# A change to a kernel

A Trainium2 kernel in raw Bass. Each change is traced through the code before it is run; then its result is given, and at the end why.

## The inputs

From the reference program:

~~~python
D_MODEL = 1024
BATCH = 1
SEQ = 512
DEPTH = 1
CHUNK = 64
Q_BLOCK = 128
HEAD_DIM = 64
H_FOX = 8
H_CHK = 8
W_FOX = H_FOX * HEAD_DIM
W_CHK = H_CHK * HEAD_DIM
LEFT_CHUNKS = 8
MAX_REL = 128
N_REL = 2 * MAX_REL + 1
N_BRANCH = 2
D_FF = 4 * D_MODEL
EPS = 1e-6
NEG = -1e30
N_IN = 3 * W_FOX + H_FOX + 3 * W_CHK + N_BRANCH * D_MODEL
SPLITS = tuple(np.cumsum([W_FOX, W_FOX, W_FOX, H_FOX, W_CHK, W_CHK, W_CHK]).tolist())
DEPTH_2 = 2
N_EVEN = (DEPTH_2 + 1) // 2
N_ODD = DEPTH_2 // 2
DN_ALPHA = (2.0 * DEPTH_2) ** 0.25
DN_BETA = (8.0 * DEPTH_2) ** -0.25
LN_EPS = 1e-5
RMS_EPS = 1e-6
GLA_HEADS = 4
GLA_DK = 64
GLA_DV = 128
GLA_GATE_RANK = 16
GLA_TAU = 16.0
GLA_QK = GLA_HEADS * GLA_DK
GLA_V = GLA_HEADS * GLA_DV
GLA_SPLITS = (GLA_QK, GLA_QK, GLA_V, GLA_V, GLA_GATE_RANK)
GLA_IN = sum(GLA_SPLITS)
GLA_OFFSETS = tuple(int(o) for o in np.cumsum(GLA_SPLITS)[:-1])
RW_HEADS = 8
RW_N = 64
RW_W = RW_HEADS * RW_N
RW_DECAY_RANK = 64
RW_A_RANK = 64
RW_GATE_RANK = 160
def setup_inputs(seed=0):
    out = dict(first_inputs(seed))
    for name, value in second_inputs(seed + 1).items():
        if name != "x":
            out[name + "_2"] = value
    return out
def setup_inputs(seed=0):
    import zlib
    import numpy as np
    out = dict(_drawn_inputs(seed))
    spreads = {}
    factors = {'norm1': 7.732,
     'norm2': 3.188,
     'gla_gate_b_2': 7.721,
     'gla_norm_g_2': 8.0,
     'rwkv_w2_2': 2.979,
     'rwkv_a0_2': 8.0,
     'rwkv_k_k_2': 8.0,
     'rwkv_k_a_2': 8.0,
     'rwkv_r_k_2': 3.261,
     'rwkv_ln_g_2': 8.0,
     'rwkv_ln_b_2': 8.0,
     'mla_q_norm_g_2': 8.0,
     'mla_w_q_b_2': 3.131,
     'mla_kv_norm_g_2': 8.0}
    for name, (base, spread) in spreads.items():
        noise = np.random.default_rng([zlib.crc32(name.encode()), seed]).standard_normal(out[name].shape)
        drawn = base * np.exp(spread * noise) if base else spread * noise
        out[name] = __import__('jax').numpy.asarray(drawn.astype(out[name].dtype))
    for name, factor in factors.items():
        out[name] = (out[name] * factor).astype(out[name].dtype)
    return out
~~~

## The kernel

This version passes the check below. Parts that the changes do not touch are left out, as marked.

~~~python
import math
from contextlib import ExitStack
import numpy as np
import concourse.bass as bass
from concourse import mybir
F32 = mybir.dt.float32
F32R = mybir.dt.float32r
BF16 = mybir.dt.bfloat16
I32 = mybir.dt.int32
ACT = mybir.ActivationFunctionType
ALU = mybir.AluOpType
AX = mybir.AxisListType
# ... lines 13 to 16 left out
NT = T // P
# ... lines 18 to 22 left out
RNCH = T // RC
# ... lines 24 to 37 left out
    def __init__(self, eng, signal, before=0):
        self.eng, self.counter, self.before, self.n = eng, signal, before, 0
# ... lines 40 to 43 left out
class Core:
# ... lines 45 to 55 left out
    def sig(self, name):
        if name not in self.counters:
            self.counters[name] = Signal(self.ctx.enter_context(self.nc.semaphore(name)))
        return self.counters[name]
    def ended(self, **counts):
        for name, n in counts.items():
# ... lines 62 to 71 left out
def constants(core, A):
    nc, ctx = core.nc, core.ctx
    core.x = core.sb(ctx, "x", [P, KD, T])
    core.ident = core.sb(ctx, "ident", [P, P])
    core.ones = core.sb(ctx, "ones", [P, 32])
    core.mean_ones = core.sb(ctx, "mean_ones", [P, P])
    core.head_ones = core.sb(ctx, "head_ones", [P, P])
    core.centre = core.sb(ctx, "centre", [P, P])
    core.head_ident = core.sb(ctx, "head_ident", [P, HD])
    core.chunk_mask = core.sb(ctx, "chunk_mask", [P, P], BF16)
    core.tri = core.sb(ctx, "tri", [P, 2, P])
    core.in_chunk = core.sb(ctx, "in_chunk", [P, CPT, HD])
    core.scan_keep = core.sb(ctx, "scan_keep", [P, T])
    core.pick_pair_head = core.sb(ctx, "pick_pair_head", [P, 4, P])
    core.of_own_half = core.sb(ctx, "of_own_half", [P, HD])
# ... lines 87 to 97 left out
    places, at = [], 0
    for name, src in vectors:
# ... lines 100 to 102 left out
        places.append((name, src, at, n))
        at += n
    core.places, core.row_tiles = places, -(-at // P)
    core.vec = core.sb(ctx, "vec", [P, core.row_tiles * P])
    core.v = {name: core.vec[:, at:at + n] for name, _, at, n in places}
# ... lines 108 to 143 left out
    core.AH = core.sb(ctx, "act_hi", [P, KD, T], F32R)
    core.AL = core.sb(ctx, "act_lo", [P, KD, T], F32R)
class Span:
    def __init__(self, signal, n):
        self.sem, self.before = signal.sem, signal.base
        signal.base += n
    def at(self, n):
        return self.sem, n + self.before
# ... lines 152 to 165 left out
        self.pair, self.which = pair, which
# ... lines 167 to 195 left out
        load.before, self.users[room] = self.users.get(room), load
# ... lines 197 to 321 left out
EDGE = 4
# ... lines 323 to 328 left out
class Gemm:
    BANKS, FEW = 6, 2
    def __init__(self, core, ctx, jobs, norms=(), first_parts=9, slots=5, few_banks=None, bank=None, given=0, few_first=None,
                 pair=None, ahead=None, home=None):
        self.core, self.ctx, self.weights, self.jobs, self.early = core, ctx, core.weights, jobs, first_parts
# ... lines 334 to 346 left out
        while n < len(tiles):
            behind = next((name for name in norms if starts[name] == n + EDGE), None)
            ahead = next((name for name in norms if starts[name] == n), None)
            if behind or ahead:
                self.edges[behind or ahead, "tail" if behind else "head"] = len(self.subs)
                for h in range(2):
                    for i in range(EDGE):
                        group = 1 if behind else (EDGE, 2)[h] if i == 0 else 0 if i < (EDGE, 2)[h] else 1
# ... lines 355 to 363 left out
        few, before = False, {}
# ... lines 365 to 594 left out
    def __init__(self, core, g, jobs, norm, high_at, low_at, sums_at, made_at, extra, extra_free, splits, free=None,
                 high_free=None):
        self.core, self.g, self.w, self.norm, self.splits, self.free = core, g, core.weights, norm, splits, free
# ... lines 598 to 618 left out
        core, half, w = self.core, T // 2, self.w
# ... lines 620 to 639 left out
        before = None
# ... lines 641 to 724 left out
        for k, after in enumerate(self.splits):
# ... lines 726 to 764 left out
        for k, after in enumerate(self.splits):
# ... lines 766 to 826 left out
class Shift(Hook):
# ... lines 828 to 833 left out
    def vector_after(self, e, n):
        if n == self.behind:
# ... lines 836 to 843 left out
    def __init__(self, core, alpha=1.0, x_ready=always):
# ... lines 845 to 875 left out
class SevenRelu(ReluSquared):
    DVE_STEPS, DVE_TAKES = (0, 0), (0, 1)
    def __init__(self, core, tiles, *places):
        super().__init__(*places)
# ... lines 880 to 993 left out
    def __init__(self, core, src, high, low, after=(-1,) * KD):
        self.src, self.high, self.low, self.after = src, high, low, after
# ... lines 996 to 998 left out
        for k, after in enumerate(self.after):
# ... lines 1000 to 1002 left out
        for k, after in enumerate(self.after):
# ... lines 1004 to 1013 left out
        self.tile, self.func, self.after = tile, func, after
        self.done = Span(core.sig("through"), len(after))
    def scalar_after(self, e, n):
        for k, after in enumerate(self.after):
# ... lines 1018 to 1023 left out
        self.k, self.cols, self.h, self.after, self.before = k, cols, h, after, before
class Norm(Hook):
    RING, LATE_SQUARES, POOL_LOWS = T * 4, False, (1, 3, 5)
    def __init__(self, core, src, n, squares, high=None, low=None, in_place=True, g=None, b=None, eps=0.0, features=D,
                 spans=HALVES, level=(-1, -1), root=(0, 0), scale=(-1, -1), ready=None, readers=(), lane=0, free=None, free_bank=None):
        self.core, self.src, self.n, self.high, self.low, self.in_place = core, src, n, high, low, in_place
# ... lines 1030 to 1047 left out
        place = 0
        for i, q in enumerate(squares):
            q.n, width = i, q.cols.stop - q.cols.start
            place = -(-place // width) * width
            q.at = place % self.RING
            place += width
# ... lines 1054 to 1188 left out
class LayerNorm(Norm):
    LATE_SQUARES, POOL_LOWS = True, (1, 3)
    def __init__(self, core, mean=(0, 0), centre=(-1, -1), **kinds):
# ... lines 1192 to 1197 left out
    def gpsimd(self, e):
# ... lines 1199 to 1205 left out
        for h, span in enumerate(HALVES):
            for i in range(EDGE - 1):
                e.wait_ge(*self.ready(EDGE + i, h))
                e.wait_ge(*self.totalled.at(EDGE - 1 + h * (EDGE - 1) + i))
                e.tensor_tensor(total[:, span], total[:, span], self.src(EDGE + i)[:, span], ALU.add)\
# ... lines 1211 to 1236 left out
    def tensor(self, e, a, b):
        for h, span in enumerate(HALVES):
            if a <= self.mean_before[h] < b:
                out = self.core.stat_bank[h][:, 0:T // 2]
                e.wait_ge(*self.totalled.at(self.totals[h]))
                e.matmul(out, self.core.mean_ones[:, :], self.core.norm_total[:, span], start=True, stop=False)
                e.wait_ge(*self.ready(self.n - 1, h))
                e.matmul(out, self.core.mean_ones[:, :], self.src(self.n - 1)[:, span], start=False, stop=True)\
# ... lines 1245 to 1258 left out
def norm_space(core, ctx, layer_norms=True, at=None, bank=None):
# ... lines 1260 to 1265 left out
    core.norm_squares = buffer("norm_squares", [P, Norm.RING])
    core.norm_stat = buffer("norm_stat", [P, 2, 3, P])
    if layer_norms:
        core.norm_total = buffer("norm_total", [P, T])
    else:
        core.norm_y = buffer("norm_y", [P, 4, T // 2])
    core.stat_bank = bank or [core.ps(ctx, f"norm_bank{n}", [P, T]) for n in range(2)]
# ... lines 1273 to 1276 left out
def behind(core, gemm, name, before, **kinds):
# ... lines 1278 to 1284 left out
def rms_between(core, g, name, before, g_vec, in_place):
    tail, head, a, b, kinds = behind(core, g, name, before, g=g_vec, in_place=in_place, eps=1e-6)
# ... lines 1287 to 1292 left out
def ln_between(core, g, name, before, layer, half):
    tail, head, a, b, kinds = behind(core, g, name, before, g=core.v[f"ln_g{layer}{half}"],
# ... lines 1295 to 1297 left out
    return LayerNorm(core, squares=squares, mean=(a + 1.5, head + 0.5), centre=(a, b), level=(a + 1, b),
                     root=(a + 4.0, head + 3.25), scale=([(b - 1, 0, 4, 2, 1), (b, 4, KD, 2, 0)], b), **kinds)
WINDOW = 2 * P
class Start(Hook):
    EARLY, LATE = (0, 1), (2, 3)
    def __init__(self, core, ctx, A, x_tok_at, scratch_at, bank):
        self.core, self.source, self.bank = core, A["x"][0].rearrange("(t p) d -> t p d", p=P), bank
# ... lines 1305 to 1313 left out
        self.loaded_g, self.loaded_rows = Span(core.sig("loaded_g"), 16), Span(core.sig("loaded_rows"), 16 * len(core.places))
# ... lines 1315 to 1328 left out
    def sync_first(self, e):
        core, weights = self.core, self.core.weights
# ... lines 1331 to 1336 left out
        for _, src, at, n in core.places:
# ... lines 1338 to 1340 left out
        core, g = self.core, self.gemm
# ... lines 1342 to 1346 left out
        core.n_ident = chain.n
# ... lines 1348 to 1350 left out
        core.n_masks = chain.n
    def tensor(self, e, a, b):
# ... lines 1353 to 1365 left out
        for place, t in enumerate(self.LATE, 1):
            if a <= place < b:
                self.turn(e, t)
        if a <= 3 < b:
            e.wait_ge(*self.kept_x.at(2 * NT))
            e.wait_ge(*self.loaded_rows.at(16 * len(self.core.places)))
# ... lines 1372 to 1452 left out
class PairAttention(Hook):
# ... lines 1454 to 1456 left out
    def __init__(self, core, bank, places, queries, keys, values, out, added, ready, before=None, apart=False, turn=2,
                 split=None):
        self.core, self.UNITS = core, len(places)
        self.PAIRS = self.UNITS // 8
        self.TURN, self.VALUES, self.OUT, self.RING = turn, turn + 1, turn + 2, turn + 1
        last, step = places[-1], places[-1] - places[-2]
        self.places = list(places) + [last + step * (n + 1) for n in range(self.OUT + 1)]
        self.queries, self.keys, self.values, self.out, self.added, self.ready = queries, keys, values, out, added, ready
        self.before, self.apart, self.split = before, apart, split
# ... lines 1466 to 1477 left out
    def steps_in(self, a, b):
        return [m for m in self.steps if a <= self.places[m] < b]
# ... lines 1480 to 1608 left out
def pair_attention_space(core, ctx, at=None):
# ... lines 1610 to 1614 left out
    core.pair_attention_space = ([tile[:, n, :] for tile in probs for n in range(tile.shape[1])], probs_T,
                                 core.sb(ctx, "far_min", [P, 4]), core.sb(ctx, "neg_max", [P, 4]), core.sb(ctx, "exp_sums", [P, 4]),
                                 core.sb(ctx, "inverse_sums", [P, 4]))
class WideMask(Hook):
    def __init__(self, core, ctx):
        self.core, self.tile = core, core.sb(ctx, "wide_mask", [P, T], BF16)
# ... lines 1621 to 1652 left out
class Forget(Hook):
    def __init__(self, core, ctx, fa, scratch_at, forget_bias, qs, ks):
        H = 8
        self.H, self.core, self.fa, self.qs, self.ks, self.forget_bias = H, core, fa, qs, ks, forget_bias
# ... lines 1657 to 1663 left out
    def place(self, g, n):
        self.g, self.n = g, n
    def wait(self, e):
        e.wait_ge(*self.row.at(16))
        e.wait_ge(*self.ones.at(1))
    def vector_after(self, e, n):
        z, steps = self.z[:, :], self.steps
        if n == self.n:
            e.wait_ge(*self.loaded.at(16))
            e.wait_ge(*self.g.act_of(self.g.subs[n]))
            e.memset(self.one[:, :], 1.0)
            e.tensor_scalar(z, self.fa[0:self.H, :], self.bias[:, 0:1], None, ALU.add).then_inc(steps.sem, 1)
            e.wait_ge(*steps.at(1))
            e.scalar_tensor_tensor(out=self.mag[:, :], in0=z, scalar=-1.0, in1=z, op0=ALU.mult, op1=ALU.max)\
             .then_inc(steps.sem, 1)
        if n == self.n + 2:
            e.wait_ge(*self.exps.at(2))
            e.scalar_tensor_tensor(out=self.log_f[:, :], in0=z, scalar=0.0, in1=self.soft[:, :], op0=ALU.min,
                                   op1=ALU.subtract).then_inc(steps.sem, 1)
            e.wait_ge(*steps.at(3))
            e.tensor_tensor_scan(self.cum[:, :], self.one[:, :], self.log_f[:, :], 0.0, ALU.mult, ALU.add)\
             .then_inc(steps.sem, 1)
            e.wait_ge(*steps.at(4))
            e.tensor_scalar(self.cum[:, :], self.cum[:, :], -1.0, None, ALU.mult).then_inc(steps.sem, 1)
    def scalar_after(self, e, n):
        if n == self.n + 1:
            e.wait_ge(*self.steps.at(2))
            e.activation(self.mag[:, :], self.mag[:, :], ACT.Exp, scale=-1.0).then_inc(self.exps.sem, 1)
            e.wait_ge(*self.exps.at(1))
            e.activation(self.soft[:, :], self.mag[:, :], ACT.Ln, bias=1.0).then_inc(self.exps.sem, 1)
    def gpsimd_first(self, e):
        e.dma_start(self.bias[:, :], self.forget_bias[0].rearrange("(h o) -> h o", o=1)).then_inc(self.loaded.sem, 16)
        e.memset(self.qs[HD:HD + 1, :, :], -1.0).then_inc(self.ones.sem, 1)
        e.wait_ge(*self.ones.at(1))
    def gpsimd(self, e):
        e.wait_ge(*self.steps.at(5))
        e.dma_start(self.ks[HD:HD + 1, :, :].rearrange("p h t -> p (h t)"), self.cum[:, :]).then_inc(self.row.sem, 16)
EXTENDED = MAX_REL * 2 + 1 + P - 1
class Relative(Hook):
    def __init__(self, core, ctx, rel_bias, scratch, near, window, extended_at):
        H = 8
        self.H, self.core, self.rel_bias, self.scratch, self.near, self.window = H, core, rel_bias, scratch, near, window
        self.ext = core.alias("rel_extended", [H, EXTENDED], F32, extended_at)
        self.far = core.sb(ctx, "rel_far", [P, H])
        self.loaded, self.extended = Span(core.sig("rel_loaded"), 16), Span(core.sig("rel_extended"), 1)
        self.stored, self.windows = Span(core.sig("rel_stored"), 16), Span(core.sig("rel_windows"), 32)
        self.made = Span(core.sig("rel_made"), 2)
    def wait(self, e):
        e.wait_ge(*self.made.at(2))
    def gpsimd_first(self, e):
        e.dma_start(self.ext[:, 0:2 * MAX_REL + 1], self.rel_bias[0]).then_inc(self.loaded.sem, 16)
    def gpsimd(self, e):
        H, last, ext, near = self.H, 2 * MAX_REL, self.ext, self.near
        e.wait_ge(*self.loaded.at(16))
        e.tensor_copy(ext[:, last + 1:EXTENDED], ext[:, last:last + 1].broadcast_to([H, EXTENDED - last - 1]))\
         .then_inc(self.extended.sem, 1)
        e.wait_ge(*self.extended.at(1))
        e.dma_start(self.scratch, ext[:, :]).then_inc(self.stored.sem, 16)
        e.wait_ge(*self.stored.at(16))
        e.dma_start(self.window[:, :, :], bass.AP(self.scratch.tensor, 1, [[1, P], [EXTENDED, H], [1, WINDOW]]))\
         .then_inc(self.windows.sem, 16)
        e.dma_start(self.far[:, :], bass.AP(self.scratch.tensor, last, [[0, P], [EXTENDED, H]]),
                    allow_slow_non_contiguous=True).then_inc(self.windows.sem, 16)
        e.wait_ge(*self.windows.at(32))
        e.tensor_tensor(near[:, :, :], spread(self.far[:, :], WINDOW, 2), self.window[:, :, ::-1], ALU.subtract)\
         .then_inc(self.made.sem, 1)
        e.wait_ge(*self.made.at(1))
        e.tensor_tensor(near[:, :, WINDOW - P:WINDOW], near[:, :, WINDOW - P:WINDOW],
                        spread(self.core.chunk_mask[:, :], H), ALU.add).then_inc(self.made.sem, 1)
class Rope(Hook):
    STEPS = 12
    def __init__(self, core, ctx, A, scratch_at, first):
        self.core, self.first, self.tiles = core, first, []
        self.positions, self.freq = A["positions_2"], A["rope_freq"]
        self.pos = core.alias("rope_pos", [P, T], I32, scratch_at)
        self.turns, self.over, self.angle, self.shifted = (
            core.alias(f"rope_{s}", [P, T], F32, scratch_at + (n + 1) * T * 4)
            for n, s in enumerate(("turns", "over", "angle", "shifted")))
        self.cosine, self.sine = (core.sb(ctx, f"rope_{s}", [P, T]) for s in ("cos", "sin"))
        self.rate, self.sign = core.sb(ctx, "rope_rate", [P, 1]), core.sb(ctx, "rope_sign", [P, 1])
        self.parity = core.alias("rope_parity", [P, HD], F32, scratch_at + 5 * T * 4)
        self.loaded, self.marked = Span(core.sig("rope_loaded"), 32), Span(core.sig("rope_marked"), 2)
# ... lines 1746 to 1752 stand in the diff
    def add_again(self, x, places):
        self.again = x, places, Span(self.core.sig("rope_again"), 16 * len(places))
    def wait(self, e, n):
        e.wait_ge(*self.tiles[n][6][2].at(16 * len(self.tiles[n][4])))
    def wait_again(self, e):
        e.wait_ge(*self.again[2].at(16 * len(self.again[1])))
    def swap(self, e, n):
        x, swapped, there, _, _, _, (swaps, _, _), part = self.tiles[n]
        e.wait_ge(*there)
        for two in range(2):
            e.dma_start(swapped[part.start + two:part.stop:2, :], x[part.start + 1 - two:part.stop:2, :]).then_inc(swaps.sem, 16)
    def place(self, e, n):
        x, _, _, behind, places, _, (_, turned, placed), _ = self.tiles[n]
        e.wait_ge(*turned.at(3 if behind is not None else 3 * NT))
        for rows, dst in places:
            e.dma_start(dst, x[rows, :]).then_inc(placed.sem, 16)
    def turn(self, e, n):
        x, swapped, _, _, _, _, (swaps, turned, _), _ = self.tiles[n]
        e.wait_ge(*self.table.at(2))
        e.wait_ge(*swaps.at(32))
        quarters = [slice(t * P, (t + 1) * P) for t in range(NT)]
        for q in quarters:
            e.tensor_tensor(swapped[:, q], swapped[:, q], self.sine[:, q], ALU.mult).then_inc(turned.sem, 1)
            e.tensor_tensor(x[:, q], x[:, q], self.cosine[:, q], ALU.mult).then_inc(turned.sem, 1)
        e.wait_ge(*turned.at(2 * NT))
        for q in quarters:
            e.tensor_tensor(x[:, q], x[:, q], swapped[:, q], ALU.add).then_inc(turned.sem, 1)
    def load(self, e):
        e.dma_start(self.pos[:, :], self.positions[0].partition_broadcast(P)).then_inc(self.loaded.sem, 16)
        e.dma_start(self.rate[:, :], self.freq).then_inc(self.loaded.sem, 16)
        e.memset(self.parity[:, :], 1.0).then_inc(self.marked.sem, 1)
        e.wait_ge(*self.marked.at(1))
        e.affine_select(out=self.parity[:, :], in_=self.parity[:, :], compare_op=ALU.not_equal, fill=-1.0, base=0,
# ... lines 1786 to 1797 stand in the diff
            self.place(e, n)
    def vector_after(self, e, n):
        step = n - self.first
        if 0 <= step <= self.STEPS:
            self.table_step(e, step)
        for x, swapped, there, behind, _, scale, (swaps, turned, _), part in self.tiles:
            if n == behind:
                x, swapped = x[part, :], swapped[part, :]
                e.wait_ge(*there)
                e.wait_ge(*self.table.at(2))
                e.wait_ge(*swaps.at(32))
                e.scalar_tensor_tensor(out=swapped, in0=swapped, scalar=scale, in1=self.sine[part, :], op0=ALU.mult,
                                       op1=ALU.mult).then_inc(turned.sem, 1)
                e.scalar_tensor_tensor(out=x, in0=x, scalar=scale, in1=self.cosine[part, :], op0=ALU.mult, op1=ALU.mult)\
                 .then_inc(turned.sem, 1)
                e.wait_ge(*turned.at(2))
                e.tensor_tensor(x, x, swapped, ALU.add).then_inc(turned.sem, 1)
    def table_step(self, e, step):
        ts, stt = e.tensor_scalar, e.scalar_tensor_tensor
        angle, turns, shifted, over = (x[:, :] for x in (self.angle, self.turns, self.shifted, self.over))
        if step == 0:
            e.wait_ge(*self.loaded.at(32))
            ins = e.tensor_copy(angle, self.pos[:, :])
        else:
            e.wait_ge(*self.made.at(step))
        if step == 1:
            ins = ts(angle, angle, self.rate[:, 0:1], None, ALU.mult)
        elif step == 2:
            ins = ts(turns, angle, 1.0 / (2 * np.pi), ROUND, ALU.mult, ALU.add)
        elif step == 3:
            ins = ts(turns, turns, -ROUND, None, ALU.add)
        elif 4 <= step <= 6:
            ins = stt(out=angle, in0=turns, scalar=-TWO_PI[step - 4], in1=angle, op0=ALU.mult, op1=ALU.add)
        elif step == 7:
            ins = ts(shifted, angle, np.pi / 2, None, ALU.add)
        elif step == 8:
            ins = ts(over, shifted, np.pi, None, ALU.is_gt)
        elif step == 9:
            ins = stt(out=shifted, in0=over, scalar=-2 * np.pi, in1=shifted, op0=ALU.mult, op1=ALU.add)
        elif step == 10:
            ins = ts(angle, angle, PI_IN, -PI_IN, ALU.min, ALU.max)
        elif step == 11:
            ins = ts(shifted, shifted, PI_IN, -PI_IN, ALU.min, ALU.max)
        elif step == 12:
            e.wait_ge(*self.marked.at(2))
            ins = e.tensor_reduce(self.sign[:, 0:1], self.parity[:, :], AX.X, ALU.min)
        ins.then_inc(self.made.sem, 1)
    def scalar_after(self, e, n):
        if n == self.first + self.STEPS + 1:
            e.wait_ge(*self.made.at(self.STEPS + 1))
            e.activation(self.cosine[:, :], self.shifted[:, :], ACT.Sin).then_inc(self.table.sem, 1)
            e.activation(self.sine[:, :], self.angle[:, :], ACT.Sin, scale=self.sign[:, 0:1]).then_inc(self.table.sem, 1)
class RopeLoad(Hook):
    def __init__(self, rope, free):
        self.rope, self.free = rope, free
    def gpsimd(self, e):
        e.wait_ge(*self.free)
        self.rope.load(e)
class RopeFirst(Hook):
    def __init__(self, rope):
        self.rope = rope
    def gpsimd(self, e):
        self.rope.swap(e, 0)
class Results:
    def __init__(self, signal, names):
        self.counter, self.names = signal, list(names)
        self.index = {name: n + 1 for n, name in enumerate(self.names)}
        assert len(self.index) == len(self.names)
        self.marked = 0
    def mark(self, instruction, name):
        assert self.names[self.marked] == name, (self.names[self.marked], name)
        self.marked += 1
        instruction.then_inc(self.counter.sem, 1)
    def at(self, name, it=0, ahead=0):
        return self.counter.at(it * len(self.names) + (ahead * len(self.names) + self.index[name]))
    def before(self, it):
        return self.counter.at(it * len(self.names))
class Named(Span):
    def __init__(self, signal, names):
        super().__init__(signal, len(names))
# ... lines 1878 to 1885 left out
class Gla(Hook):
    STEP, SPACING = 9.0, 2.5
    def __init__(self, core, ctx, A, first, at, tiles, bank):
        self.core, self.first, self.bank = core, first, bank
# ... lines 1890 to 1925 left out
    def now(self, a, b, place):
        return a <= self.first + place < b
# ... lines 1928 to 2159 left out
class FirstPair(Hook):
# ... lines 2161 to 2167 left out
        self.core, self.rw, self.first, self.gla = core, rw, first, gla
# ... lines 2169 to 2173 left out
        core.recurrent_at = hid_at
        core.recurrent = decay, rate, gate, _ = [core.alias(f"rw_{s}", [P, 4, T], F32, hid_at + n * 4 * T * 4)
                                                 for n, s in enumerate(("decay", "rate", "gate", "spare"))]
# ... lines 2177 to 2193 left out
    def now(self, a, b, place):
        return a <= self.first + place < b
# ... lines 2196 to 2214 left out
    def tensor(self, e, a, b):
        core, pe = self.core, self.pe
# ... lines 2217 to 2225 left out
        for place, (name, free, bank) in zip(self.RATES, rates):
            if self.now(a, b, place):
# ... lines 2228 to 2268 left out
    def scalar(self, e, a, b):
# ... lines 2270 to 2279 left out
        for place, (name, bank, dst, bias) in zip(self.SIGMOIDS, sigmoids):
            if self.now(a, b, place):
# ... lines 2282 to 2987 left out
class States(Hook):
# ... lines 2989 to 2991 left out
    def __init__(self, core, o, y, q, G, S, gate, squares, stat, early, bank):
        self.core, self.o, self.y, self.q, self.G, self.S, self.gate = core, o, y, q, G, S, gate
        self.squares, self.stat, self.early = squares, stat, early
        self.step_bank, self.y_banks, self.stat_bank, self.root_bank = bank[3], bank[4:6], bank[6], bank[7]
        places = [(self.step_at(n), 0, f"S{n}") for n in range(1, RNCH)]
        for kind, (name, at) in enumerate((("centre", self.CENTRE), ("var", self.VAR), ("root", self.ROOT))):
            places += [(at[t], 1 + kind, f"{name}{t}") for t in range(NT)]
        fin = lambda t: [f"{s}{t}" for s in ("yr", "yg", "out")]
        level = lambda t: [f"var{t}", f"inverse{t}"]
        self.pe = Named(core.sig("rws_pe"), [f"{s}{n}" for _, _, name in sorted(places) for s, n in
# ... lines 3002 to 3202 left out
def plan(core, A):
# ... lines 3204 to 3245 left out
    for layer, mixed in enumerate(("even_w_out_2", "mla_w_out_2")):
# ... lines 3247 to 3265 left out
        if layer == 0:
# ... lines 3267 to 3269 left out
            for quad in range(4):
                if quad < 2:
                    jobs[f"v{quad}"] = TokenJob(w, f"v{quad}", 2, lambda k, n=quad: [
                        (i, 1, 0, T, kv_b[:, i, 8 * n:8 * n + 8, HD:2 * HD]) for i in range(2)])
                if quad:
                    add(f"qr{quad}", 1, 6, heads(q_b, 6, quad, HD, ROPE))
                add(f"kn{quad}", 2, 2, heads(kv_b, 2, 2 * quad, 0, HD, 2), group=2)
                if quad == 0:
                    add(f"qr{quad}", 1, 6, heads(q_b, 6, quad, HD, ROPE))
                add(f"qn{quad}", 2, 6, heads(q_b, 6, 2 * quad, 0, HD))
CHUNKS = [(0, 6), (6, 8), (14, 8)]
RW_ORDER = (4, 0, 12, 5, 1, 6, 2, 7, 3, 8, 9, 10, 11, 13)
def first_attentions(core, ctx, A, scratch, o, o_at, wide, wide_at):
# ... lines 3283 to 3288 left out
    core.ahead = tuple(core.alias(f"ahead_{s}", [P, KD * P], F32R, ahead_at + n * KD * P * 4) for n, s in enumerate(("hi", "lo")))
    pair_attention_space(core, ctx)
    core.causal_mask = core.sb(ctx, "causal_mask", [P, T], BF16)
# ... lines 3292 to 3311 left out
    forget.place(g, g.last_sub(J["fa"], 0).n)
# ... lines 3313 to 3337 left out
def mix_and_ffn(core, ctx, A, o, o_at, wide, wide_at):
# ... lines 3339 to 3385 left out
    shift.behind = g.start_of(J["gla_v"])
# ... lines 3387 to 3392 left out
    core.first_pair = FirstPair(core, ctx, A, wide, hid_at, wide_at + 15 * T * 4, gate_at + T * 4, gla.last_at, g.start_of(J["rw"]), gla, bank[2:8])
    core.first_pair.g = g
# ... lines 3395 to 3401 left out
    def __init__(self, core, layer, tmp, hid_hi, hid_lo, mixed, token_end=None):
        J = core.jobs
        self.core, self.layer = core, layer
# ... lines 3405 to 3438 left out
def even_out_to_end(core, ctx, A, o, o_at, out):
# ... lines 3440 to 3444 left out
    norm_space(core, ctx, at=norm_at, bank=bank[6:8])
# ... lines 3446 to 3461 left out
    v = core.alias("mla_v", [P, NT, 2 * T], F32, values_at)
    k_pe = core.alias("mla_k_pe", [P, T], F32, norm_at + 7 * size)
    qr, swapped = (core.alias(f"mla_{s}", [P, 2, T], F32, act_at + (n * KD + 6) * size) for n, s in
                   enumerate(("qr", "swapped")))
    pair_attention_space(core, ctx, (o_at + 6 * size, norm_at, norm_at + 2 * size))
    act = operand_of(core.AH, core.AL)
    end = TokenEnd(core, ctx, A, out, values_at, norm_at + 4 * size)
    odd = SwigluFfn(core, 1, tmp, hid_hi, hid_lo, ["mix1"], token_end=end)
    def normed(e, s, k):
        ffn.second_norm.wait(e, s, k)
    def x_placed(e, s, k):
        if s.u == 0:
            ffn.second_norm.wait_placed(e)
    def kv_normed(e, s, k):
        kv_norm.wait(e, s, k)
    def q_normed(e, s, k):
        q_norm.wait(e, s, k)
    for name, epilogue in (("kv", Keep(tile_of(o, 6))), ("q", Keep(tile_of(o)))):
        J[name].bind(act, normed, epilogue)
    turning = slice(HD, HD + ROPE)
    J["k_pe"].keep_weights(core, ctx)
    J["k_pe"].bind(lambda s, k: core.x[:, k, :], lambda e, s, k: ffn.second_norm.wait_placed(e), KeepSum(k_pe[turning, :], HD))
    for n in range(2):
        J[f"v{n}"].bind(operand_of(kv_hi, kv_lo), kv_normed, Keep(lambda u, n=n: v[:, u, n * T:(n + 1) * T]))
    scale = -(HD + ROPE) ** -0.5
    for quad in range(4):
        J[f"kn{quad}"].bind(operand_of(kv_hi, kv_lo), always, KeepHeads(lambda h, quad=quad: ks[:, quad % 2, h, :]))
        J[f"qr{quad}"].bind(act, q_normed, Keep(lambda u, quad=quad: qr[:, quad % 2, :]))
        J[f"qn{quad}"].bind(act, always, KeepHeads(lambda h, quad=quad: qs[:, quad % 2, h, :], scale=scale))
    names = ffn.names + ["kv", "q", "k_pe"]
    names += ["v0", "kn0", "qr0", "qn0", "v1", "qr1", "kn1", "qn1", "qr2", "kn2", "qn2", "qr3", "kn3", "qn3"]
    split = MixSplit(core, tile_of(o), tile_of(core.AH), tile_of(core.AL), SPLIT_STEPS, core.weights.used.at(J["qn3"].parts[-1].g + 1))
    J["mix1"].bind(act, split.ready, Residual(core, DN_ALPHA, x_placed))
    g = Gemm(core, ctx, [J[name] for name in names + odd.names], norms=("up00", "kv", "up10"), few_banks=J["v1"], bank=bank, given=8,
             few_first=J["mix0a"], pair=J["mix1"])
    states.g = g
    ffn.norms(g, "kv")
    end.place(g, core.stat_bank, J["down11"], J["last0"], (J["last0"], J["last1"]), g.made.at(g.last_sub(J["up12"], 15).made))
    head, v0 = g.edges["kv", "head"], g.start_of(J["v0"])
    kv_norm = Norm(core, tile_of(o, 6), 2, [Square(k, WHOLE, 0, head + 4 + k, head + 7) for k in range(2)],
                   tile_of(kv_hi), tile_of(kv_lo), g=core.v["kv_g"], eps=1e-6, features=MLA_KV, spans=(WHOLE,),
                   level=(head + 6,), root=(head + 9,), scale=(head + 8,), readers=(v0,),
                   ready=lambda k, h: J["kv"].epilogue.there(g, g.sub_of(J["kv"], k, 1)))
    there = [g.last_sub(J["q"], k).n for k in range(6)]
    q_norm = Norm(core, tile_of(o), 6, [Square(k, WHOLE, 0, there[k], there[min(k | 3, 5)] + 1.5) for k in range(6)],
                  tile_of(core.AH), tile_of(core.AL), g=core.v["q_g"], eps=1e-6, features=MLA_Q, spans=(WHOLE,),
                  level=(v0 - 1,), root=(v0 + 3,), scale=(v0 + 2,), readers=(g.start_of(J["qr0"]),), lane=1,
                  free=kv_norm.summed.at(2), free_bank=kv_norm.inverted.at(1),
                  ready=lambda k, h: J["q"].epilogue.there(g, g.sub_of(J["q"], k, 1)))
    odd.norms(g, None)
    rope = Rope(core, ctx, A, values_at, g.start_of(J["up00"]) + 4)
    wide_mask = WideMask(core, ctx)
    splits = [g.start_of(J["down00"]) + 2 + k for k in range(4)]
    extra = norm_at + 14 * KD * P, tmp_at + size
    even_seven = SevenProducts(core, g, [J["up01"], J["up02"]], ffn.first_norm, core.wide_at, o_at, norm_at, norm_at + 8 * KD * P,
                               extra, [ffn.first_norm.hi.at(2 * KD), g.act_of(g.last_sub(J["up00"], 10))], splits, high_free=rope.table.at(2))
    rope.add(k_pe, swapped[:, 1, :], g.dve_of(g.last_sub(J["k_pe"], 0)), v0 + 3,
             [(turning, ks[turning, 0, h, :]) for h in range(4)], scale, turning)
    rope.add_again(k_pe, [(turning, ks[turning, 1, h, :]) for h in range(4)])
    for quad in range(4):
        sub = g.last_sub(J[f"qr{quad}"], 0)
        rope.add(qr[:, quad % 2, :], swapped[:, quad % 2, :], g.act_of(sub), None if quad else sub.n + 1,
                 [(slice(32 * h, 32 * h + 32), qs[HD:HD + ROPE, quad % 2, h, :]) for h in range(4)])
    def ready(e, n):
        if n % 8 == 0:
            e.wait_ge(*g.act_of(g.last_sub(J[f"qn{n // 16}"], n // 8 % 2)))
        if n % 16 == 0:
            if n == 0:
                wide_mask.wait(e)
                rope.wait(e, 0)
            elif n == 16:
                rope.wait_again(e)
            rope.wait(e, n // 16 + 1)
    def causal(head, keys):
        return wide_mask.tile[:, T - keys:T]
    def of_quad(tensor):
        return lambda head: tensor[0:HD + ROPE, head // 4 % 2, head % 4, :]
    places = []
    for quad in range(4):
        span = [(g.last_sub(J[f"qn{quad}"], 1).n, 4.1)] if quad else []
# ... lines 3542 to 3548 stand in the diff
                        lambda kt, head: v[:, kt, HD * head:HD * head + HD], tile_of(o), causal, ready, turn=3, split=split)
    split.attention = mla
    splits = [g.start_of(J["down10"]) + 2 + k for k in range(4)]
    odd_seven = SevenProducts(core, g, [J["up11"], J["up12"]], odd.first_norm, core.wide_at, o_at, norm_at, norm_at + 8 * KD * P,
                              (norm_at + 14 * KD * P, tmp_at + size), [g.dve_of(g.last_sub(J["up10"], 11))], splits)
    g.late = range(g.start_of(J["v1"]), g.start_of(J["mix1"]))
    g.run(wide_mask, states, RopeLoad(rope, states.dve.of("lo3")), ffn.first_norm, even_seven, ffn.second_norm, kv_norm, RopeFirst(rope), q_norm, rope, mla,
          odd.first_norm, odd_seven, end)
    core.stage_no += 1
SPLIT_STEPS = (51, 52, 53, 54, 55, 57)
LAST_PLACES = [0.5, 0.7, 0.9] + [1.03 + 0.11 * n for n in range(13)]
def places_over(span, n, behind):
    total, found = sum(t for _, t in span) - behind, []
    for i in range(n):
        left = behind + (i + 0.5) / n * total
        for sub, t in span:
            if left < t:
                found.append(sub + left / t)
                break
            left -= t
    return found
class TokenResidual(Epilogue):
    ACT_TAKES = (0, 0)
    def __init__(self, token_end, half):
        self.token_end, self.half = token_end, half
    def scalar(self, e, g, s):
        return
    def vector(self, e, g, s):
        x = self.token_end.rows(s.u, self.half)
        e.wait_ge(*g.finished(s))
        e.wait_ge(*self.token_end.kept.at(2 * s.u + self.half + 1))
        e.tensor_tensor(x, x, s.acc, ALU.add).then_inc(g.dve.sem, 1)
class TokenEnd(Hook):
    def __init__(self, core, ctx, A, out, x_at, rows_at):
        self.core, self.out = core, out[0].rearrange("(t p) d -> t p d", p=P)
        self.sources = A["ln_g_2"][1, 1], A["ln_b_2"][1, 1]
        self.x = core.alias("end_x", [P, NT, D], F32, x_at)
        self.g_rows, self.b_rows = (core.alias(f"end_{s}", [P, D], F32, rows_at + n * D * 4) for n, s in enumerate("gb"))
        self.stats, self.moments = core.sb(ctx, "end_stats", [P, NT, 2, 6]), core.sb(ctx, "end_moments", [P, NT, 2])
        self.level, self.inverse, self.root = (core.sb(ctx, f"end_{s}", [P, NT]) for s in ("level", "inverse", "root"))
        self.loaded, self.stored = Span(core.sig("end_loaded"), 32), Span(core.sig("end_stored"), 16 * 2 * NT)
        self.turned, self.kept = Span(core.sig("end_turned"), 2 * NT), Span(core.sig("end_kept"), 2 * NT)
        self.counted, self.gathered = Span(core.sig("end_counted"), 2 * NT), Span(core.sig("end_gathered"), NT)
        self.levelled, self.inverted = Span(core.sig("end_levelled"), NT), Span(core.sig("end_inverted"), NT)
        self.rooted = Span(core.sig("end_rooted"), NT)
        self.centred, self.done = Span(core.sig("end_centred"), 2 * NT), Span(core.sig("end_done"), 2 * NT)
    def place(self, g, bank, before, beside, last, rows_free):
        self.g, self.bank, self.before, self.rows_free = g, bank, before, rows_free
        self.turn_at = g.start_of(beside) + 2.0
        self.subs = [[g.last_sub(job, t) for job in last] for t in range(NT)]
    def rows(self, t, half):
        return self.x[:, t, half * T:(half + 1) * T]
    def gpsimd(self, e):
        e.wait_ge(*self.rows_free)
        for dst, src in zip((self.g_rows, self.b_rows), self.sources):
            e.dma_start(dst[:, :], src.partition_broadcast(P)).then_inc(self.loaded.sem, 16)
    def tensor(self, e, a, b):
        for t in range(NT):
            if a <= self.turn_at + t / 2 < b:
                if t == 0:
                    e.wait_ge(*self.g.dve_of(self.g.last_sub(self.before, KD - 1)))
                    e.wait_ge(*self.rows_free)
                for half in range(2):
                    if t:
                        e.wait_ge(*self.kept.at(2 * t + half - 1))
                    for k in range(4):
                        last = e.transpose(self.bank[half][:, k * P:(k + 1) * P],
                                           self.core.x[:, 4 * half + k, t * P:(t + 1) * P], self.core.ident[:, :])
                    last.then_inc(self.turned.sem, 1)
    def scalar(self, e, a, b):
        for t in range(NT):
            if a <= self.turn_at + t / 2 < b:
                for half in range(2):
                    e.wait_ge(*self.turned.at(2 * t + half + 1))
                    e.activation(self.rows(t, half), self.bank[half][:, :], ACT.Copy).then_inc(self.kept.sem, 1)
    def scalar_after(self, e, m):
        for t in range(NT):
            if m == self.subs[t][1].n:
                e.wait_ge(*self.inverted.at(t + 1))
                e.activation(self.root[:, t:t + 1], self.inverse[:, t:t + 1], ACT.Sqrt).then_inc(self.rooted.sem, 1)
# ... lines 3629 to 3668 left out
        core.wide, core.wide_at = wide, wide_at
# ... lines 3670 to 3678 left out
        core.leading = operand_of(core.AH, core.AL)
# ... lines 3680 to 3691 left out
        core = Core(nc, ctx)
        scratch = nc.dram_tensor("rel_scratch", (8, EXTENDED), F32, kind="Internal").ap()
        core.weights, core.jobs, core.free_wide = Weights(core, ctx), {}, ExitStack()
# ... lines 3695 to 3715 left out
~~~

## The check

Each version is built for the chip and then run in the instruction-level simulator with its race detector on. The run must end, and the outputs must be finite and agree with the reference within bounds. A version can fail by a data race, a semaphore race, a deadlock, NaN or inf, wrong values, a read of memory that it has not written, or a refusal by the build. The simulator fills memory that was never written with NaN and refuses most reads of bytes that still belong to an earlier tile. The race detector takes semaphore waits and drains, with what follows from them, as order. Queue order serves between TensorE's matmuls and transposes, except in the row-tile case below; on another engine it does not order a compute instruction's write after an earlier compute instruction's read, whatever the distance. It also counts as data races, when nothing orders them, two engines on one PSUM bank and 32-partition quadrant, reads included; two matmuls from different row tiles of one tiling mode into one bank and quadrant; and two Pool instructions in which different Q7 cores both read or both write the same 16 partitions, the cores being counted from each operand's start partition. A wait on an engine's compute instruction covers its earlier compute instructions. Most reads of SBUF or PSUM bytes last written under another tensor's name are refused, padding included.

## Change 1, to the kernel above

~~~diff
--- before.py
+++ after.py
@@ -1746,7 +1746,7 @@
         self.made, self.table = Span(core.sig("rope_made"), self.STEPS + 1), Span(core.sig("rope_table"), 2)
     def add(self, x, swapped, there, behind, places, scale=1.0, part=slice(0, P)):
         n = len(self.tiles)
-        counts = [Span(self.core.sig("rope_swapped"), 32), Span(self.core.sig("rope_turned"), 3 if behind is not None else 3 * NT),
+        counts = [Span(self.core.sig(f"rope_swapped{n % 2}"), 32), Span(self.core.sig("rope_turned"), 3 if behind is not None else 3 * NT),
                   Span(self.core.sig("rope_placed"), 16 * len(places))]
         self.tiles.append((x, swapped, there, behind, places, scale, counts, part))
         return n
@@ -1786,12 +1786,12 @@
                         pattern=[[-2, HD]], channel_multiplier=1).then_inc(self.marked.sem, 1)
         e.wait_ge(*self.marked.at(2))
     def gpsimd(self, e):
+        self.swap(e, 1)
         self.place(e, 0)
-        self.swap(e, 1)
+        self.place(e, 1)
         x, places, placed = self.again
         for rows, dst in places:
             e.dma_start(dst, x[rows, :]).then_inc(placed.sem, 16)
-        self.place(e, 1)
         for n in range(2, len(self.tiles)):
             self.swap(e, n)
             self.turn(e, n)
@@ -3542,7 +3542,7 @@
         if quad < 3:
             rotary, keys, plain = (g.start_of(J[f"{s}{quad + 1}"]) for s in ("qr", "kn", "qn"))
             span += [(rotary, 4.1), (keys, 1.4), (keys + 1, 1.4), (plain, 4.1)]
-            places += places_over(span, 16, 2.0)
+            places += places_over(span, 16, 2.0 if quad else 3.4)
         else:
             places += [span[0][0] + place for place in LAST_PLACES]
     mla = PairAttention(core, bank[2:8], places, of_quad(qs), of_quad(ks),
~~~

### Trace

1. Hunks in order.
   - `add`: the swap counter becomes `rope_swapped{n % 2}`. Tiles 0, 2, 4 use one semaphore and tiles 1, 3 the other; `rope_turned` and `rope_placed` stay shared.
   - `Rope.gpsimd`: the order becomes swap 1, place 0, place 1, again. It was place 0, swap 1, again, place 1.
   - `places`: quad 0 starts with `behind` 3.4 instead of 2.0.

2. Swap counts. Each `swap` issues two DMAs of 16. Semaphore 0 has bases 0, 32, 64 for tiles 0, 2, 4, so the waits are 32, 64, 96. Semaphore 1 has bases 0 and 32 for tiles 1 and 3, so the waits are 32 and 64. Can swap 2 fill the wait of tile 0? Place 0 waits `turned.at(3)`, and VectorE increments that only after its wait of 32. Swap 2 comes after place 0. Swap 3 likewise follows place 1, which waits for 6 on `rope_turned`. Swap 4 follows `turn(2)`, which waits for 64 itself. All are closed. Leaving swap 0 and swap 1 on one semaphore would have mixed them; the split removes that.

3. Can the new order deadlock? `RopeFirst` issues swap 0 earlier on Pool. VectorE turns tile 0 at `v0 + 3`, and needs `swaps.at(32)` and the table. Swap 1 then waits for the ScalarE epilogue of `qr0`. Place 0 is now held until then, and its count is waited for only in `ready` at n = 0, placed in `qr1`. The job order is v0, kn0, qr0, qn0, v1, qr1, so `qr0` does not depend on place 0. VectorE turns tile 1 at the sub after `qr0`; its swap is already issued. No printed cycle arises.

4. `rope_turned` is shared. Tile 0 has values 1 to 3, tile 1 has 4 to 6. VectorE can now reach 6 before Pool waits for 3. Can tile 1 meet that wait in place of tile 0? Both sets come from VectorE, whose queue the Trainium skill calls strict FIFO, and the check says that a wait on an engine's instruction covers earlier ones. Tile 2's increments come from Pool, after place 1 has waited for 6. Closed.

5. Buffers. Tile 0 uses `swapped[:, 1, :]`, tile 1 uses `swapped[:, 0, :]` and `qr[:, 0, :]`, so early swap 1 does not touch tile 0's bytes. Swap 2 writes `swapped[:, 1, :]` after place 0 has waited for tile 0's add. Place 0 writes `ks` slot 0, place 1 writes `qs` slot 0 and the again copies write `ks` slot 1: disjoint. The again copies only read `k_pe`, which place 0's wait shows finished; `wait_again` still stands at n = 16.

6. `rope_placed` is shared: tile 0 counts 64, tile 1 counts 64 with base 64. Could place 1's DMAs help meet the wait of 64? Place 1 waits for tile 1's add, not for place 0's completion. Formerly swap 1 was queued between the two and waited for by VectorE; now it precedes both. The Trainium skill warns that two DMAs in flight on one semaphore can mix their counts. This is a real suspicion on the `wait(e, 0)` count.

7. What follows from it for data: at n = 0 `ready` calls `rope.wait(e, 0)` and then `rope.wait(e, 1)`, that is 64 and then 128. Place 2 adds only after `turn(2)` has waited for swap 2, queued behind place 1. The scores therefore start only with both placements counted in full. A mixed early pass of 64 exposes no bytes. Whether the detector marks the intermediate wait depends on how it orders DMAs of one Pool queue, which no printed line decides. The order place 0 then place 1 on that queue is unchanged.

8. Places. Quad 0 spans 4.1 + 1.4 + 1.4 + 4.1 = 11.0. With 3.4, total = 7.6. Unit 0: 3.6375, `qr1` + 0.887. Unit 8: 3.4 + 4.0375 = 7.4375, less 6.9 is 0.5375, `qn1` + 0.131. Unit 15: 10.7625, `qn1` + 0.942; it was + 0.931. Quad 1 starts at the last `qn1` sub + 0.588, so the list still rises, with 64 entries. Quad 0's scores stay ahead of `qr2` and `kn2`, whose epilogues rewrite slot 0. The stages of `PairAttention` are left out.

9. Weighing. The riskiest access is the pair of placements on `rope_placed`; the back-to-back waits of 64 and 128 protect the data, and both placements stay on one queue in their old order. Swaps, turns and slots are ordered by the lines above. The forecast is a pass, with a semaphore race on `rope_placed` as the chief alternative.

Verdict before the run: it passes the check (chance of passing: 62 in 100).

### Result

The version failed with a semaphore race.

~~~text
SemaphoreRace: PE (I-17292) waits for semaphore $223 rope_placed >= 64, which can be met by Pool (I-13099) (incremented it to 16), Pool (I-13100) (incremented it to 32), Pool (I-13101) (incremented it to 48), Pool (I-13102) (incremented it to 64) and also by Pool (I-13104) (incremented it to 80), Pool (I-13105) (incremented it to 96), Pool (I-13106) (incremented it to 112), Pool (I-13107) (incremented it to 128): on hardware the wait may pass after either.
~~~

## Trying a fix

Step 6 found it: counts 16 to 64 (I-13099 to I-13102) are place 0's DMAs, 80 to 128 (I-13104 to I-13107) place 1's, which the moved `self.place(e, 1)` no longer orders after them. PE's `rope.wait(e, 0)` needs a semaphore without tile 1's increments.

~~~diff
--- before.py
+++ after.py
@@ -1748,5 +1748,5 @@
         n = len(self.tiles)
         counts = [Span(self.core.sig(f"rope_swapped{n % 2}"), 32), Span(self.core.sig("rope_turned"), 3 if behind is not None else 3 * NT),
-                  Span(self.core.sig("rope_placed"), 16 * len(places))]
+                  Span(self.core.sig(f"rope_placed{n % 2}"), 16 * len(places))]
         self.tiles.append((x, swapped, there, behind, places, scale, counts, part))
         return n
~~~

Tiles 0 and 1 now each wait for 64 on a semaphore of their own. Tile 2 returns to tile 0's semaphore, but swap 2 waits for the `qr1` epilogue, likely behind PE's wait, and the message lists no increment past 128. Tile 3 follows `qr2`, behind tile 1's wait. One more semaphore beyond number 223 should fit. The remaining risks are the left-out attention stages at the moved places and a second race that this one hid. Chance of passing: 82 in 100.

The patched version passed the check.

The run confirms that separate counters end the `rope_placed` race and that the moved order and places pass with them; the patched version was not run on a chip. The patch ends the reported ambiguity: PE's first 64 now names tile 0's placements alone. As `ready` waits for both placements in either version, the patch only quiets the check here. It gives up no overlap and no part of the change, at the price of one more semaphore. No run tested the moved placements and the 3.4 start separately.

## Why change 1 failed

The check's rule decides: a wait must not be open to increments that are ordered neither after it nor after those it counts. The Trainium skill's DMA page gives the same hazard for two DMAs sharing a semaphore. Before, VectorE's wait for swap 1, queued between the placements, likely gave that order. What took it away is the move of `self.swap(e, 1)` ahead of `self.place(e, 0)`; the move of `self.place(e, 1)`, which the try names, only put it ahead of the `again` copies, for whose completion Pool does not wait. In this code only the checker objects: `ready` goes straight on to the wait for both placements (not run on a chip).

The trace in hindsight. Step 6 reached the fault, down to "Formerly swap 1 was queued between the two and waited for by VectorE; now it precedes both." Step 7 then dropped it: "Whether the detector marks the intermediate wait depends on how it orders DMAs of one Pool queue, which no printed line decides." Printed lines do bear on it: the check takes semaphore waits and drains as order, names queue order as serving between TensorE instructions, and lists a semaphore race as a failure of its own beside a data race. The 128 wait answers whether bytes are exposed, which is a different question from whether the 64 wait is ambiguous.

Step 9 rested its forecast of a pass on the true clause "both placements stay on one queue in their old order": the order of issue was kept, but VectorE's wait for swap 1 no longer ties place 1 to what was queued after place 0. The same diff split `rope_swapped` for this reason, as step 2 noticed, and the patched version does the same for `rope_placed`. The numbers in steps 2 and 8 recount correctly.

To carry over. When a change moves DMAs that share a counter, or the work queued between them, find what formerly ordered their increments; if it is gone, and nothing else orders the later increments after the lower wait or after the increments that it counts, the lower wait is a semaphore race even when a later, larger wait protects the data.
